# Two-layer hybrid model: state-space scan, windowed and memory attention, MLPs

A Trainium2 kernel in raw Bass, and a series of changes to it. Each change is traced through the code, then its result is given.

Weights stream in panels through two raw buffers; the scalar engine copies each panel to whi, the vector engine subtracts to get wlo, and the tensor engine multiplies the hi and lo parts into four PSUM banks. The first layer runs memory attention during its z groups, then a four-tap convolution with a tanh-based silu that fills xbcT in five trips of four tiles, then a chunked scan over xbcT. The scan's gated result is split into y0hi and y0lo and joins the memory result, ymhi0 and ymlo0, in the output projection. Buffers are placed by hand at offsets in one arena, so many of them share bytes at different times. Only counted semaphores order the engines and DMAs, and those counts also guard every reuse of bytes.

## The inputs

The reference program's inputs, by name, type and shape:

~~~text
x: float32 [1, 512, 1024]
mem: float32 [1, 256, 1024]
ssd_w_in: float32 [1, 1024, 4632]
ssd_conv_w: float32 [1, 4, 2560]
ssd_conv_b: float32 [1, 2560]
ssd_dt_bias: float32 [1, 24]
ssd_A_log: float32 [1, 24]
ssd_D: float32 [1, 24]
ssd_gate_norm: float32 [1, 1536]
ssd_w_out: float32 [1, 2048, 1024]
swa_w_in: float32 [1, 1024, 2048]
swa_sinks: float32 [1, 16]
swa_w_out: float32 [1, 1536, 1024]
rel_bias: float32 [32, 16]
mem_norm: float32 [2, 1024]
w_mem_kv: float32 [2, 1024, 1024]
norm_mix_pre: float32 [2, 1024]
norm_mix_post: float32 [2, 1024]
norm_mlp_pre: float32 [2, 1024]
norm_mlp_post: float32 [2, 1024]
w_up: float32 [2, 1024, 4096]
w_down: float32 [2, 4096, 1024]
~~~

## The kernel

This version passes the check below. Parts that the changes do not touch are left out, as marked.

~~~python
import math
from contextlib import ExitStack
import numpy as np
import concourse.bass as bass
from concourse import mybir
F32 = mybir.dt.float32
F32R = mybir.dt.float32r
ALU = mybir.AluOpType
ACT = mybir.ActivationFunctionType
AX = mybir.AxisListType
P = 128
T, D, FF, M = 512, 1024, 4096, 256
KT, NT, MT = D // P, T // P, M // P
EPS = 1e-6
HD, SH, SG, SR = 64, 24, 4, 6
SI = SH * HD
XBC = SI + 2 * SG * P
TAPS = 4
C_DT, C_QM0 = SI + XBC, SI + XBC + SH
QH, KVH, CH = 16, 4, 64
NCH = T // CH
MH = 4
NBUCKET, REL = 32, 192
LOOK = 3
B_MEM, N_MEM = 0, 0
B_Q0, N_Q0 = 4, 4
B_Z, N_Z, G_Z = 5, 5, 3
B_X, N_X, G_X = 8, 8, 5
B_W0, N_W0 = 13, 13
B_F0, N_F0 = 17, 15
B_KV, N_KV = 33, 27
B_QA, N_QA = 34, 28
B_Q1, N_Q1 = 35, 29
B_QB, N_QB = 36, 30
B_W1, N_W1 = 37, 31
B_F1, N_F1 = 40, 33
N_PANELS = 4 * (B_F1 + 16)
ARENA = 211968
POOL = 83456
# ... lines 40 to 42 left out
def bucket_onehot():
    rel = np.arange(-127, 65)
    n = np.abs(rel)
    f = np.float32
    large = 8 + (np.log(np.maximum(n, 1).astype(f) / f(8)) / f(math.log(16)) * f(8)).astype(np.int32)
    bucket = np.where(rel > 0, 16, 0) + np.where(n < 8, n, np.minimum(large, 15))
    return (np.arange(NBUCKET)[:, None] == bucket[None, :]).astype(f)
def build(nc, a, out):
    ctx = ExitStack()
    with ctx:
        def sem(name):
            return ctx.enter_context(nc.semaphore(name))
        base = (nc.sbuf_base + 31) // 32 * 32
        ctx.enter_context(nc.sbuf_tensor("arena", [P, ARENA // 4], F32))
        pool = base + POOL
        at = [base]
        def put(name, shape, dt=F32, off=None):
            size = int(np.prod(shape[1:])) * 4
            where = at[0] if off is None else pool + int(off * 1024)
            assert where + size <= base + ARENA, name
            if off is None:
                at[0] += (size + 31) // 32 * 32
            return nc.alloc_sbuf_tensor_at(name, shape, dt, offset=where)
# ... lines 66 to 106 left out
        qmT0 = put("qmT0", [P, MH, T], F32, 24)
        mp0 = [put(f"mp0{i}", [P, 2, M], F32, 32 + 2 * i) for i in range(2)]
        mpT0 = [put(f"mpT0{i}", [P, MT, T], F32, 36 + 4 * i) for i in range(2)]
        ymhi0 = put("ymhi0", [P, MH, T], F32R, 64)
        ymlo0 = put("ymlo0", [P, MH, T], F32R, 72)
        xpad = [put(f"xpad{i}", [P, TAPS - 1 + T], F32, 84 + 2.03125 * i) for i in range(2)]
        conv = [put(f"conv{i}", [P, T], F32, 88.0625 + 2 * i) for i in range(2)]
        tanh = [put(f"tanh{i}", [P, T], F32, 80 + 2 * i) for i in range(2)]
        dtw = put("dtw", [P, KT, SH], F32, 85)
        dthi = put("dthi", [P, KT, SH], F32R, 86)
        dtlo = put("dtlo", [P, KT, SH], F32R, 87)
        dtT = put("dtT", [SH, T], F32, 88)
        Xdt = put("Xdt", [P, SH, HD], F32, 80)
        yacc = put("yacc", [P, SH, HD], F32, 94)
        Xdec = [put(f"Xdec{i}", [P, SR, HD], F32, 100 + 1.5 * i) for i in range(2)]
        yoff = put("yoff", [P, SR, HD], F32, 103)
        ysq = put("ysq", [P, SR * HD], F32, 104.5)
        state = put("state", [P, SH, HD], F32, 106)
        Btok = put("Btok", [P, SG, P], F32, 112)
        CBm = put("CBm", [P, SG, P], F32, 114)
        Eseg = [put(f"Eseg{i}", [P, 3, P], F32, 116 + 1.5 * i) for i in range(2)]
        Mseg = [put(f"Mseg{i}", [P, 3, P], F32, 119 + 1.5 * i) for i in range(2)]
        seg_in = [put(f"seg_in{i}", [P, 3, P], F32, 122 + 1.5 * i) for i in range(2)]
        y0hi = put("y0hi", [P, 12, T], F32R, 24)
        y0lo = put("y0lo", [P, 12, T], F32R, 94)
        outT = put("outT", [P, 2, 4, T], F32, 0)
        out_t = outT[:, :, :, :].rearrange("p j b t -> p (j b) t")
        sq = [put(f"sq{i}", [P, T], F32, 16 + 2 * i) for i in range(2)]
        ub = [put(f"ub{i}", [P, T], F32, 20 + 2 * i) for i in range(2)]
        rstd = put("rstd", [P, T], F32, 88)
        sqsum = put("sqsum", [P, T], F32, 90)
        hidhi = put("hidhi", [P, 4, 4, T], F32R, 24)
        hidlo = put("hidlo", [P, 4, 4, T], F32R, 56)
        kT = put("kT", [CH, KVH, T], F32, 0)
        V = put("V", [P, NT, KVH * CH], F32, 8)
        V2 = put("V2", [P, NT, KVH * CH], F32, 12)
        qmT1 = put("qmT1", [P, MH, T], F32, 16)
# ... lines 144 to 162 left out
        G = [ctx.enter_context(nc.psum_tensor(f"G{i}", [P, 512], F32)) for i in range(4)]
        X = [ctx.enter_context(nc.psum_tensor(f"X{i}", [P, 512], F32)) for i in range(4)]
# ... lines 165 to 176 left out
        par_tr, par_done = sem("par_tr"), sem("par_done")
        rel_mm, rel_sb, rel_out = sem("rel_mm"), sem("rel_sb"), sem("rel_out")
        tr_ready = sem("tr_ready")
        h_ready = sem("h_ready")
        sq_ready, sq_used = sem("sq_ready"), sem("sq_used")
        hsq_ready, hsq_added = sem("hsq_ready"), sem("hsq_added")
        cmean_ready, croot_ready, diag_ready, rrow_ready = (
            sem(n) for n in ("cmean_ready", "croot_ready", "diag_ready", "rrow_ready"))
        rstd_ready = sem("rstd_ready")
        root_ready = sem("root_ready")
        u_ready, uhi_ready, ulo_ready = sem("u_ready"), sem("uhi_ready"), sem("ulo_ready")
        psq_ready, psq_added = sem("psq_ready"), sem("psq_added")
        z_tanh, conv_step, conv_ready, x_tanh, xbc_done = (
            sem(n) for n in ("z_tanh", "conv_step", "conv_ready", "x_tanh", "xbc_done"))
        dthi_done, dtlo_done, dt_mm, dt_copied, dt_tr = (
            sem(n) for n in ("dthi_done", "dtlo_done", "dt_mm", "dt_copied", "dt_tr"))
        dt_act, dt_dve = sem("dt_act"), sem("dt_dve")
        cs_mm, cs_exp = sem("cs_mm"), sem("cs_exp")
        s_tr, s_xread, s_bread, s_cb, s_cbm = (
            sem(n) for n in ("s_tr", "s_xread", "s_bread", "s_cb", "s_cbm"))
        s_in, s_seg, s_exp, s_m = sem("s_in"), sem("s_seg"), sem("s_exp"), sem("s_m")
        s_xdec, s_st, s_state, s_decayed = (
            sem(n) for n in ("s_xdec", "s_st", "s_state", "s_decayed"))
        s_off, s_y, s_yread, s_gated, s_gsq = (
            sem(n) for n in ("s_off", "s_y", "s_yread", "s_gated", "s_gsq"))
# ... lines 202 to 211 left out
        skew = nc.dram_tensor("bias_rows", (QH, CH * REL), F32, kind="Internal").ap()
        def group_ready(eng, n, p_end, b):
            if b < 3:
                eng.wait_ge(out_ready, 3 * n + b + 1)
            else:
                eng.wait_ge(panel_done, p_end)
# ... lines 218 to 220 left out
            def load(src, blk, q):
                if not (isinstance(blk, int) and 4 * blk + q < 2):
                    sp.wait_ge(lo_done, 4 * blk + q - 1)
                sp.dma_start(raw[q % 2][:, :, :], src).then_inc(raw_in[q % 2], 16)
            def view(w, c0, groups):
                return w[:, c0:c0 + 512 * groups].rearrange("(q k p) (j n) -> q j p k n", k=2, p=P, n=512)
# ... lines 227 to 280 left out
        def _(ps):
            ps.memset(ident[:, :], 0.0).then_inc(pool_step, 1)
            ps.memset(upper[:, :], 1.0).then_inc(pool_step, 1)
            ps.memset(after[:, :], 1.0).then_inc(pool_step, 1)
            ps.wait_ge(pool_step, 3)
            ps.affine_select(out=ident[:, :], in_=ident[:, :], compare_op=ALU.not_equal, fill=1.0,
                             base=0, pattern=[[-1, P]], channel_multiplier=1).then_inc(consts, 1)
            ps.memset(mean[:, :], 1.0 / D).then_inc(consts, 1)
            ps.affine_select(out=upper[:, :], in_=upper[:, :], compare_op=ALU.is_ge, fill=0.0,
                             base=0, pattern=[[1, P]], channel_multiplier=-1).then_inc(consts, 1)
            ps.affine_select(out=after[:, :], in_=after[:, :], compare_op=ALU.is_gt, fill=0.0,
                             base=0, pattern=[[-1, P]], channel_multiplier=1).then_inc(consts, 1)
            ps.memset(ones[:, :], 1.0).then_inc(consts, 1)
            ps.wait_ge(consts, 5)
            ps.wait_ge(dt_dve, 12)
            ps.wait_ge(cs_exp, 1)
            dA, aft, tot = (small[:, r, :].rearrange("p (t h) -> p t h", t=NT) for r in (R_DA, R_AFT, R_TOT))
            def decay(u):
                c, g = divmod(u, SG)
                gh = slice(SR * g, SR * g + SR)
                ps.wait_ge(s_state, u - SG + 1)
                ps.wait_ge(s_off, u - SG + 1)
                ps.tensor_tensor(state[:, gh, :], state[:, gh, :],
                                 tot[:, c, gh].unsqueeze(2).to_broadcast([P, SR, HD]),
                                 ALU.mult).then_inc(s_decayed, 1)
            for c in range(NT):
                for g in range(SG):
                    u = SG * c + g
                    for r in range(2):
                        h0 = SR * g + 3 * r
                        if u >= 1:
                            ps.wait_ge(s_seg, 2 * u + r - 1)
                        ps.tensor_tensor(seg_in[r][:, :, :], upper[:, :].unsqueeze(1).to_broadcast([P, 3, P]),
                                         dA[:, c, h0:h0 + 3].unsqueeze(2).to_broadcast([P, 3, P]),
# ... lines 315 to 319 left out
                    gh = slice(SR * g, SR * g + SR)
                    ps.wait_ge(s_xread, 6 * (c + 1))
                    if u >= 2:
                        ps.wait_ge(s_st, u - 1)
                    ps.tensor_tensor(Xdec[u % 2][:, :, :], Xdt[:, gh, :],
                                     aft[:, c, gh].unsqueeze(2).to_broadcast([P, SR, HD]),
                                     ALU.mult).then_inc(s_xdec, 1)
            def add_squares(m):
                for k in range(1, KT):
                    ps.wait_ge(hsq_ready, 8 * (m - 2) + k + 1)
                    if k >= 2:
                        ps.wait_ge(hsq_added, 7 * (m - 2) + k - 1)
                    ps.tensor_tensor(sqsum[:, :], sqsum[:, :], sq[k % 2][:, :], ALU.add).then_inc(hsq_added, 1)
            add_squares(2)
            add_squares(3)
            for b in (2, 3):
                ps.wait_ge(bank_free[b], N_KV + 1)
            ps.tensor_copy(V2[0:CH, :, :], V[0:CH, :, :]).then_inc(v2_done, 1)
            ps.tensor_copy(V2[CH:P, 1:NT, :], V[CH:P, 0:NT - 1, :]).then_inc(v2_done, 1)
            add_squares(4)
        @block.scalar
        def _(act):
# ... lines 342 to 354 left out
            for j, name in enumerate(("ssd_dt_bias", "ssd_A_log", "ssd_D")):
                act.dma_start(bcast[:, j, :], a[name].to_broadcast([P, SH])).then_inc(bc_in, 16)
            act.dma_start(sink_row[:, :], a["swa_sinks"].to_broadcast([P, QH])).then_inc(sink_in, 16)
            def hi(blk, q):
                if isinstance(blk, int) and 4 * blk + q >= N_PANELS:
                    return
                act.wait_ge(raw_in[q % 2], 32 * blk + 16 * (q // 2) + 16)
                if not (isinstance(blk, int) and blk == 0):
                    act.wait_ge(panel_done, 4 * blk + q - 3)
                act.activation(whi[q][:, :, :], raw[q % 2][:, :, :], ACT.Copy).then_inc(hi_done, 1)
            def ahead(blk, qs=range(4)):
                for q in qs:
                    hi(blk + (q + LOOK) // 4, (q + LOOK) % 4)
            def squares(m, src, bufs):
                cols = src.shape[2]
                for k in range(KT):
                    act.wait_ge(h_ready, 8 * m + k + 1)
                    if k >= 2:
                        act.wait_ge(sq_used, S0[m] + k - 1)
                    act.activation(bufs[k % 2][:, 0:cols], src[:, k, :], ACT.Square).then_inc(sq_ready, 1)
            def root(m, dst):
                act.wait_ge(sq_used, S0[m] + KT)
                act.activation(dst, X[0][:, 0:dst.shape[1]], ACT.Sqrt, bias=eps[:, 0:1]).then_inc(root_ready, 1)
            def u_hi(c0, dst, bufs):
                for k in range(KT):
                    act.wait_ge(u_ready, c0 + k + 1)
                    act.activation(dst[:, k, :], bufs[k % 2][:, 0:dst.shape[2]], ACT.Copy).then_inc(uhi_ready, 1)
            def root_column(n):
                act.wait_ge(cmean_ready, n + 1)
                act.activation(rcol[:, 0, :], X[0][:, 0:NT], ACT.Sqrt, bias=eps[:, 0:1]).then_inc(croot_ready, 1)
            def root_row(m):
                root_column(2 * m - 3)
                act.wait_ge(rrow_ready, 2 * m - 2)
                act.activation(rstd[:, :], X[1][:, :], ACT.Copy).then_inc(rstd_ready, 1)
            def pre_norm(m, gain):
                for k in range(KT):
                    act.wait_ge(h_ready, 8 * m + k + 1)
                    act.activation(uhi[:, k, :], hT[:, k, :], ACT.Copy, scale=gain[:, k:k + 1]).then_inc(uhi_ready, 1)
                    if k == 0:
                        act.wait_ge(cmean_ready, 2 * m - 3)
# ... lines 395 to 399 left out
                    act.activation(dst[:, :], hT[:, k, :], ACT.Square).then_inc(hsq_ready, 1)
            def mem_copy(i, j):
                n = 2 * i + j
                for b in range(4):
                    group_ready(act, N_MEM + n, 4 * (B_MEM + n) + 4, b)
                    dst = memKT[i][:, b, :] if j == 0 else memV[i][:, b // 2, M * (b % 2):M * (b % 2) + M]
                    act.activation(dst, G[b][:, 0:M], ACT.Copy).then_inc(bank_free[b], 1)
            act.wait_ge(eps_done, 1)
            for q in range(2):
                hi(0, q)
            act.wait_ge(rel_mm, 1)
            act.activation(rel_t[:, :], X[3][0:QH, 256:256 + REL], ACT.Copy).then_inc(rel_sb, 1)
            act.wait_ge(rel_sb, 1)
            act.dma_start(skew.rearrange("h (q r) -> h q r", r=REL),
                          rel_t[:, :].unsqueeze(1).to_broadcast([QH, CH, REL])).then_inc(rel_out, 16)
            hi(0, 2)
            squares(0, memT, sq0)
            root(0, rstd_m[:, :])
            u_hi(0, mhi[0], ub0)
            ahead(B_MEM)
            mem_copy(0, 0)
            squares(1, hT, sq0)
            ahead(B_MEM + 1)
            mem_copy(0, 1)
            root(1, rstd[:, :])
            u_hi(8, mhi[1], ub0)
            ahead(B_MEM + 2)
            u_hi(U0[1], uhi, ub0)
            mem_copy(1, 0)
            ahead(B_MEM + 3)
            mem_copy(1, 1)
            act.wait_ge(dtw_in, 16)
            act.activation(dthi[:, :, :], dtw[:, :, :], ACT.Copy).then_inc(dthi_done, 1)
            def memory_exp(i, mp, B, n):
                act.wait_ge(ma_neg, 8 * i + n + 1)
                if n >= 2:
                    act.wait_ge(ma_tr, 8 * i + n - 1)
                for t in range(2):
                    j = 2 * n + t
                    act.activation(mp[n % 2][:, t, :], B[n % 2][:, M * t:M * t + M], ACT.Exp,
                                   bias=msum[:, 1, j:j + 1], accum_out=msum[:, 2, j:j + 1]).then_inc(ma_exp, 1)
            def memory_step(i, mp, mpT, yh, B, n):
                h, tp = divmod(n, 2)
                act.wait_ge(ma_tr, 8 * i + n + 1)
                act.activation(mpT[h % 2][:, :, 256 * tp:256 * tp + 256],
                               B[2][:, :].rearrange("p (m n) -> p m n", m=MT), ACT.Copy).then_inc(ma_pT, 1)
                if n + 1 < 2 * MH:
                    memory_exp(i, mp, B, n + 1)
                if tp == 0 and h >= 1:
                    memory_out(i, yh, B, h - 1)
            def memory_out(i, yh, B, h):
                act.wait_ge(ma_o, 4 * i + h + 1)
                act.activation(yh[:, h, :], B[3][:, :], ACT.Copy).then_inc(ma_hi, 1)
            ahead(B_Q0)
            for b in range(4):
                group_ready(act, N_Q0, 4 * B_Q0 + 4, b)
                act.activation(qmT0[:, b, :], G[b][:, :], ACT.Copy, scale=float(P) ** -0.5).then_inc(bank_free[b], 1)
            for j in range(G_Z):
                for q in range(4):
                    ahead(B_Z + j, (q,))
                    n = 4 * j + q - 2
                    if n == -2:
                        act.wait_ge(dt_mm, 1)
                        act.activation(dtT[:, :], X[1][0:SH, :], ACT.Copy).then_inc(dt_copied, 1)
                        act.wait_ge(bc_in, 48)
                        act.activation(small[:, R_A, 0:SH], bcast[:, 1, :], ACT.Exp).then_inc(dt_act, 1)
                        act.wait_ge(dt_dve, 2)
                        act.activation(small[:, R_E, :], small[:, R_ABS, :], ACT.Exp, scale=-1.0).then_inc(dt_act, 1)
                        act.wait_ge(dt_dve, 3)
                        act.activation(small[:, R_LN, :], small[:, R_1E, :], ACT.Ln).then_inc(dt_act, 1)
# ... lines 470 to 472 left out
                        memory_step(0, mp0, mpT0, ymhi0, X, n)
                    elif n == 2 * MH:
                        memory_out(0, ymhi0, X, MH - 1)
                for b in range(4):
                    group_ready(act, N_Z + j, 4 * (B_Z + j) + 4, b)
                    if b >= 2 or j >= 1:
                        act.wait_ge(bank_free[(b + 2) % 4], N_Z + j + b // 2)
                    act.activation(tanh[b % 2][:, :], G[b][:, :], ACT.Tanh, scale=0.5).then_inc(z_tanh, 1)
            with act.Fori(0, G_X) as j:
                ahead(B_X + j)
                def x_copy(b):
                    group_ready(act, N_X + j, 4 * (B_X + j) + 4, b)
                    act.activation(xpad[b % 2][:, TAPS - 1:], G[b][:, :], ACT.Copy).then_inc(bank_free[b], 1)
                def x_tanh_of(b):
                    act.wait_ge(conv_ready, 4 * j + b + 1)
                    act.activation(tanh[b % 2][:, :], conv[b % 2][:, :], ACT.Tanh).then_inc(x_tanh, 1)
                x_copy(0)
                for b in range(1, 4):
                    x_copy(b)
                    x_tanh_of(b - 1)
                x_tanh_of(3)
            act.wait_ge(cs_mm, 3)
            act.activation(small[:, R_CS:R_TOT + 1, :],
                           X[1][:, 0:3 * NT * SH].rearrange("p (a n) -> p a n", a=3), ACT.Exp).then_inc(cs_exp, 1)
            def gate_square(u):
                c, g = divmod(u, SG)
                act.wait_ge(s_gated, u + 1)
                act.activation(ysq[:, :], sz_t[:, c, 384 * g:384 * g + 384], ACT.Square,
                               accum_out=gsum[:, 0, u:u + 1]).then_inc(s_gsq, 1)
            for c in range(NT):
                act.wait_ge(s_tr, 4 * c + 4)
                if c > 0:
                    act.wait_ge(s_st, SG * c)
                act.activation(Btok[:, :, :], G[3][:, :].rearrange("p (a n) -> p a n", a=SG),
                               ACT.Copy).then_inc(s_bread, 1)
                for g in range(SG):
                    u = SG * c + g
# ... lines 510 to 523 left out
            act.activation(gsum[:, 1, :], gsum[:, 0, :], ACT.Sqrt, bias=eps[:, 0:1],
                           scale=SG / SI).then_inc(gate_root, 1)
            act.wait_ge(rel_out, 16)
            rowsv = skew[:, CH - 1:CH - 1 + CH * (REL - 1)].rearrange("(r s) (q n) -> s q r n", s=2, n=REL - 1)
            for s in range(2):
                act.dma_start(bias[CH * s:CH * s + CH, :, :], rowsv[s][:, :, 0:P]).then_inc(bias_in, 16)
            for f in range(12):
                act.wait_ge(y_tr, f + 1)
                act.activation(y0hi[:, f, :], X[f % 2][:, :], ACT.Copy, scale=g_gate[:, f:f + 1]).then_inc(y_hi, 1)
            def post_square(m, k, buf, src):
                if k >= 2:
                    act.wait_ge(psq_added, 8 * m + k - 1)
                act.activation(buf, src, ACT.Square).then_inc(psq_ready, 1)
            def out_proj(n0, blk, pan, m):
                act.activation(eps[:, 4:5], eps[:, 0:1], ACT.Sqrt)
                for j in range(2):
# ... lines 540 to 542 left out
                    for b in range(4):
                        group_ready(act, n0 + j, 4 * blk + pan * (j + 1), b)
                        act.activation(outT[:, j, b, :], G[b][:, :], ACT.Copy).then_inc(bank_free[b], 1)
                        act.wait_ge(bank_free[b], n0 + j + 1)
                        post_square(m, 4 * j + b, sq[b % 2][:, :], outT[:, j, b, :])
            def mlp(i, n0, blk):
                def up(f, j, first=False):
# ... lines 550 to 555 left out
                    def square(b):
                        act.wait_ge(bank_free[b], n0 + 6 * f + j + 1)
                        act.activation(sq[b % 2][:, :], ub[b % 2][:, :], ACT.Square).then_inc(hidsq_done, 1)
                    def hid_hi(b):
                        act.wait_ge(hidsq_done, c + b + 1)
                        act.activation(hidhi[:, j, b, :], sq[b % 2][:, :], ACT.Copy).then_inc(hhi_done, 1)
                    square(0)
                    for b in range(1, 4):
# ... lines 564 to 569 left out
                for f in range(2):
                    with act.Fori(1 - f, 4) as j:
                        up(f, j)
                    for j in range(2):
# ... lines 574 to 576 left out
                        for b in range(4):
                            if f == 0:
                                group_ready(act, n, 4 * b0 + 8, b)
                                act.activation(outT[:, j, b, :], G[b][:, :], ACT.Copy).then_inc(bank_free[b], 1)
                            else:
                                act.wait_ge(bank_free[b], n + 1)
                                post_square(2 * i + 1, 4 * j + b, sq[b % 2][:, :], outT[:, j, b, :])
            out_proj(N_W0, B_W0, 8, 0)
# ... lines 585 to 594 left out
            for b in (2, 3):
                group_ready(act, N_KV, 4 * B_KV + 4, b)
                for t in (2 * b - 4, 2 * b - 3):
                    va = act.activation(V[:, t, :], G[b][:, 256 * (t % 2):256 * (t % 2) + 256],
                                        ACT.Copy, scale=rcol[:, 1, t:t + 1])
                va.then_inc(bank_free[b], 1)
            def w_exp(u):
                w = P if u % NCH else CH
# ... lines 603 to 608 left out
            def w_out(u):
                hf, c = divmod(u, NCH)
                act.wait_ge(a_o, u + 1)
                act.activation(y1hi[:, 4 * hf:4 * hf + 4, CH * c:CH * c + CH],
                               X[3][:, 0:256].rearrange("p (r q) -> p r q", r=4), ACT.Copy).then_inc(a_hi, 1)
# ... lines 614 to 642 left out
            for k in range(0, KT, 2):
                act.wait_ge(o_tr, k + 1)
                act.activation(o_tok[:, :, P * k:P * k + P], G[k % 4][:, :].rearrange("p (t n) -> p t n", t=NT),
                               ACT.Copy).then_inc(o_copied[0], 1)
        @block.vector
        def _(dve):
            steps = [0]
            def link(ins):
                steps[0] += 1
                ins.then_inc(dve_step, 1)
                dve.wait_ge(dve_step, steps[0])
            def lo(blk, q):
                if isinstance(blk, int) and 4 * blk + q >= N_PANELS:
                    return
                dve.wait_ge(hi_done, 4 * blk + q + 1)
                dve.tensor_tensor(wlo[q][:, :, :], raw[q % 2][:, :, :], whi[q][:, :, :].bitcast(F32),
                                  ALU.subtract).then_inc(lo_done, 1)
            def ahead(blk, qs=range(4)):
                for q in qs:
                    lo(blk + (q + LOOK) // 4, (q + LOOK) % 4)
            def u_tiles(c0, src, gain, rt, bufs, hi_t, lo_t):
                def u_lo(k):
                    dve.wait_ge(uhi_ready, c0 + k + 1)
                    dve.tensor_tensor(lo_t[:, k, :], bufs[k % 2][:, 0:cols], hi_t[:, k, :].bitcast(F32),
                                      ALU.subtract).then_inc(ulo_ready, 1)
                cols = src.shape[2]
                for k in range(KT):
                    if c0 + k >= 2:
                        dve.wait_ge(ulo_ready, c0 + k - 1)
                    dve.scalar_tensor_tensor(out=bufs[k % 2][:, 0:cols], in0=src[:, k, :], scalar=gain[:, k:k + 1],
                                             in1=rt, op0=ALU.mult, op1=ALU.mult).then_inc(u_ready, 1)
                    if k >= 1:
                        u_lo(k - 1)
                u_lo(KT - 1)
            def post_add(m, k):
# ... lines 678 to 680 left out
                else:
                    dve.wait_ge(psq_added, 8 * m + k)
                    dve.tensor_tensor(sqsum[:, :], sqsum[:, :], sq[k % 2][:, :], ALU.add).then_inc(psq_added, 1)
            def root_diagonal(n):
                dve.wait_ge(croot_ready, n + 1)
                link(dve.reciprocal(rcol[:, 1, :], rcol[:, 0, :]))
                dve.tensor_tensor(ub[1][:, :].rearrange("p (t n) -> p t n", t=NT),
                                  ident[:, :].unsqueeze(1).to_broadcast([P, NT, P]),
                                  rcol[:, 1, :].unsqueeze(2).to_broadcast([P, NT, P]), ALU.mult).then_inc(diag_ready, 1)
            def post_norm(m, gain, gain_pre=None, blk=None):
                def u_lo(k):
                    dve.wait_ge(uhi_ready, U0[m + 2] + k + 1)
                    dve.scalar_tensor_tensor(out=ulo[:, k, :], in0=hT[:, k, :], scalar=gain_pre[:, k:k + 1],
                                             in1=uhi[:, k, :].bitcast(F32), op0=ALU.mult,
                                             op1=ALU.subtract).then_inc(ulo_ready, 1)
# ... lines 696 to 699 left out
                for k in range(KT):
# ... lines 701 to 705 left out
                    dve.wait_ge(dve_step, steps[0])
                    dve.tensor_tensor(hT[:, k, :], hT[:, k, :], ub[k % 2][:, :], ALU.add).then_inc(h_ready, 1)
                if gain_pre is not None:
                    u_lo(KT - 1)
            def pre_root(m):
                dve.wait_ge(h_ready, 8 * m + 8)
                root_diagonal(2 * m - 3)
# ... lines 713 to 716 left out
            for k in range(KT):
                dve.wait_ge(tr_ready, k // 2 + 1)
                dve.tensor_copy(memT[:, k, :], G[k // 2][:, M * (k % 2):M * (k % 2) + M]).then_inc(h_ready, 1)
            for q in range(LOOK):
                lo(0, q)
            dve.wait_ge(root_ready, 1)
            link(dve.reciprocal(rstd_m[:, :], rstd_m[:, :]))
            dve.wait_ge(par_done, 2)
            u_tiles(0, memT, g_mem[0], rstd_m[:, :], ub0, mhi[0], mlo[0])
            ahead(B_MEM)
            for k in range(KT):
                dve.wait_ge(tr_ready, 4 + k + 1)
                dve.tensor_copy(hT[:, k, :], X[1 + k % 3][:, :]).then_inc(h_ready, 1)
            ahead(B_MEM + 1)
            u_tiles(8, memT, g_mem[1], rstd_m[:, :], ub0, mhi[1], mlo[1])
            ahead(B_MEM + 2)
            dve.wait_ge(root_ready, 2)
            link(dve.reciprocal(rstd[:, :], rstd[:, :]))
            u_tiles(U0[1], hT, g_mix_pre[0], rstd[:, :], ub0, uhi, ulo)
            ahead(B_MEM + 3)
            dve.wait_ge(dthi_done, 1)
            dve.tensor_tensor(dtlo[:, :, :], dtw[:, :, :], dthi[:, :, :].bitcast(F32),
                              ALU.subtract).then_inc(dtlo_done, 1)
            n_dt = [0]
            def dt_link(ins):
                n_dt[0] += 1
                ins.then_inc(dt_dve, 1)
                dve.wait_ge(dt_dve, n_dt[0])
            def row(r):
                return small[:, r, :]
            def by_tile(r):
                return small[:, r, :].rearrange("p (t h) -> p t h", t=NT)
            def head_row(v, n=NT):
                return v.unsqueeze(1).to_broadcast([P, n, SH])
# ... lines 751 to 772 left out
            def maxima(i, B, n):
                j = 2 * n
                dve.wait_ge(ma_s, 8 * i + n + 1)
                link(dve.tensor_reduce(msum[:, 0, j:j + 2], B[n % 2][:, :].rearrange("p (t n) -> p t n", t=2),
                                       AX.X, ALU.max))
                dve.tensor_scalar(msum[:, 1, j:j + 2], msum[:, 0, j:j + 2], -1.0, None, ALU.mult).then_inc(ma_neg, 1)
            def memory_lo(i, yh, yl, B, h):
                dve.wait_ge(ma_hi, 4 * i + h + 1)
                dve.tensor_tensor(yl[:, h, :], B[3][:, :], yh[:, h, :].bitcast(F32), ALU.subtract).then_inc(ma_lo, 1)
# ... lines 782 to 793 left out
            for j in range(G_Z):
# ... lines 795 to 798 left out
                        softplus()
                    elif n == -1:
                        maxima(0, X, 0)
                    elif n < 2 * MH:
                        memory_step(0, mp0, ymhi0, ymlo0, X, n)
                    elif n == 2 * MH:
                        memory_lo(0, ymhi0, ymlo0, X, MH - 1)
                for b in range(4):
                    dve.wait_ge(z_tanh, 4 * j + b + 1)
                    dve.scalar_tensor_tensor(out=sz[:, b, j, :], in0=tanh[b % 2][:, :], scalar=1.0,
                                             in1=G[b][:, :], op0=ALU.add, op1=ALU.mult).then_inc(bank_free[b], 1)
            for i in range(2):
                link(dve.memset(xpad[i][:, 0:TAPS - 1], 0.0))
            dve.wait_ge(rel_out, 16)
            with dve.Fori(0, G_X) as j:
                ahead(B_X + j)
                def convolve(b):
                    dve.wait_ge(bank_free[b], N_X + j + 1)
                    c, x = conv[b % 2][:, :], xpad[b % 2]
                    dve.tensor_scalar(c, x[:, TAPS - 1:TAPS - 1 + T], conv_w[:, TAPS - 1, j, b:b + 1],
                                      conv_b[:, j, b:b + 1], ALU.mult, ALU.add).then_inc(conv_step, 1)
                    for n, w in enumerate((2, 1, 0)):
                        dve.wait_ge(conv_step, 12 * j + 3 * b + n + 1)
                        dve.scalar_tensor_tensor(out=c, in0=x[:, w:w + T], scalar=conv_w[:, w, j, b:b + 1], in1=c,
                                                 op0=ALU.mult, op1=ALU.add).then_inc(conv_ready if w == 0 else conv_step, 1)
                def silu(b):
                    dve.wait_ge(x_tanh, 4 * j + b + 1)
                    dve.scalar_tensor_tensor(out=xbcT[:, j, b, :], in0=tanh[b % 2][:, :], scalar=1.0,
                                             in1=conv[b % 2][:, :], op0=ALU.add, op1=ALU.mult).then_inc(xbc_done, 1)
                    dve.wait_ge(xbc_done, 4 * j + b + 1)
                convolve(0)
                for b in range(1, 4):
                    convolve(b)
                    silu(b - 1)
                silu(3)
            cs, dt = by_tile(R_CS), by_tile(R_DT)
            def masked(u):
                g = u % SG
                for r in range(2):
                    dve.wait_ge(s_exp, 2 * u + r + 1)
                    if u >= 1:
                        dve.wait_ge(s_y, u)
                    dve.tensor_tensor(Mseg[r][:, :, :], Eseg[r][:, :, :],
                                      CBm[:, g:g + 1, :].to_broadcast([P, 3, P]), ALU.mult).then_inc(s_m, 1)
            def finish(u):
                c, g = divmod(u, SG)
                gh = slice(SR * g, SR * g + SR)
# ... lines 846 to 850 left out
                dve.tensor_tensor(yacc[:, gh, :], Ybank[g % 2][:, 0:384].rearrange("p (h d) -> p h d", d=HD),
                                  yacc[:, gh, :], ALU.add).then_inc(s_yread, 1)
                dve.wait_ge(s_yread, u + 1)
                if c > 0:
# ... lines 855 to 858 left out
                if c < NT - 1:
# ... lines 860 to 863 left out
                    else:
                        dve.wait_ge(s_decayed, u - SG + 1)
                        dve.tensor_tensor(state[:, gh, :], new, state[:, gh, :], ALU.add).then_inc(s_state, 1)
            dve.wait_ge(cs_exp, 1)
            for c in range(NT):
# ... lines 869 to 908 left out
            def mlp(i, n0, blk):
                def up(f, j, first=False):
# ... lines 911 to 917 left out
                    def relu(b):
                        group_ready(dve, n0 + 6 * f + j, 4 * (blk + 8 * f + j) + 4, b)
                        dve.scalar_tensor_tensor(out=ub[b % 2][:, :], in0=G[b][:, :], scalar=0.0,
                                                 in1=rstd[:, :], op0=ALU.max, op1=ALU.mult).then_inc(bank_free[b], 1)
                    def hid_lo(b):
                        dve.wait_ge(hhi_done, c + b + 1)
                        dve.tensor_tensor(hidlo[:, j, b, :], sq[b % 2][:, :], hidhi[:, j, b, :].bitcast(F32),
                                          ALU.subtract).then_inc(hid_done, 1)
# ... lines 926 to 933 left out
                for f in range(2):
                    with dve.Fori(1 - f, 4) as j:
                        up(f, j)
                    for j in range(2):
# ... lines 938 to 940 left out
                        if f == 1:
                            for b in range(4):
                                group_ready(dve, n, 4 * b0 + 8, b)
                                dve.wait_ge(bank_free[b], n0 + 5 + j)
                                dve.tensor_tensor(outT[:, j, b, :], G[b][:, :], outT[:, j, b, :],
                                                  ALU.add).then_inc(bank_free[b], 1)
# ... lines 947 to 1007 left out
            def w_lo(u):
                hf, c = divmod(u, NCH)
                where = (slice(None), slice(4 * hf, 4 * hf + 4), slice(CH * c, CH * c + CH))
                dve.wait_ge(a_hi, u + 1)
                dve.tensor_tensor(y1lo[where], X[3][:, 0:256].rearrange("p (r q) -> p r q", r=4),
                                  y1hi[where].bitcast(F32), ALU.subtract).then_inc(a_lo, 1)
            def w_step(u):
                w_norm(u)
                if u + 1 < 2 * NCH:
                    w_scores(u + 1)
                if u >= 1:
                    w_lo(u - 1)
# ... lines 1020 to 1047 left out
        def _(pe):
# ... lines 1049 to 1070 left out
                def form(b, s, k, kt):
                    xh, xl = x_of(kt)
                    cols = slice(P * b, P * b + P)
                    o = G[b][:, 0:xh.shape[1]]
                    return [(o, whi[s][:, k, cols], xh, True), (o, whi[s][:, k, cols], xl, False),
                            (o, wlo[s][:, k, cols], xh, False)]
                return form
            def x_still(hi_t, lo_t):
                def form(b, s, k, kt):
                    rows = slice(P * b, P * b + P)
                    return [(G[b][:, :], hi_t[:, kt, rows], whi[s][:, k, :], True),
                            (G[b][:, :], lo_t[:, kt, rows], whi[s][:, k, :], False),
                            (G[b][:, :], hi_t[:, kt, rows], wlo[s][:, k, :], False)]
                return form
            def x_still_mem(hi_t, lo_t):
                def form(b, s, k, kt):
                    rows, cols = slice(P * (b // 2), P * (b // 2) + P), slice(M * (b % 2), M * (b % 2) + M)
                    o = G[b][:, 0:M]
                    return [(o, hi_t[:, kt, rows], whi[s][:, k, cols], True),
                            (o, lo_t[:, kt, rows], whi[s][:, k, cols], False),
                            (o, hi_t[:, kt, rows], wlo[s][:, k, cols], False)]
# ... lines 1092 to 1103 left out
            def u_of(kt):
                return uhi[:, kt, :], ulo[:, kt, :]
            def u_wait(c0):
                return lambda kt: pe.wait_ge(ulo_ready, c0 + kt + 1)
# ... lines 1108 to 1114 left out
            def mean_column(n):
                for t in range(NT):
                    mm = pe.matmul(X[0][:, t:t + 1], sqsum[:, P * t:P * t + P], mean[:, 0:1], start=True, stop=True)
                mm.then_inc(cmean_ready, 1)
            def root_row(n):
                pe.wait_ge(diag_ready, n + 1)
                pe.matmul(X[1][:, :], ones[:, :], ub[1][:, :], start=True, stop=True).then_inc(rrow_ready, 1)
            def post_mean(m):
                pe.wait_ge(psq_added, 8 * m + 8)
                mean_column(2 * m)
                if m % 2:
                    pe.wait_ge(rstd_ready, m)
                root_row(2 * m)
# ... lines 1128 to 1160 left out
            mean_square(1, sq0, T)
            gemm(N_MEM + 1, B_MEM + 1, 4, x_still_mem(mhi[0], mlo[0]), u_wait(0))
            gemm(N_MEM + 2, B_MEM + 2, 4, weights_still(lambda kt: (mhi[1][:, kt, :], mlo[1][:, kt, :])), u_wait(8))
            gemm(N_MEM + 3, B_MEM + 3, 4, x_still_mem(mhi[1], mlo[1]), u_wait(8))
            def memory_scores(i, q, B, n):
                h, tp = divmod(n, 2)
# ... lines 1167 to 1203 left out
            def z_behind(j):
                def after_bank(q, b):
# ... lines 1206 to 1212 left out
                    elif n == -1 and b == 0:
                        for x in range(4):
                            pe.wait_ge(bank_free[x], N_Q0 + 1)
                        pe.wait_ge(dt_dve, 1)
                        memory_scores(0, qmT0, X, 0)
# ... lines 1218 to 1249 left out
                    pe.wait_ge(s_yread, u - 1)
                if c > 0:
                    pe.wait_ge(s_state, u - SG + 1)
                    pe.matmul(Obank[g % 2][:, 0:384], xbc_t[:, 16 + g, chunk],
                              state[:, gh, :].rearrange("p h d -> p (h d)"), start=True, stop=True).then_inc(s_off, 1)
                for r in range(2):
                    pe.wait_ge(s_m, 2 * u + r + 1)
                    for x in range(3):
                        h = 3 * r + x
                        mm = pe.matmul(Ybank[g % 2][:, HD * h:HD * h + HD], Mseg[r][:, x, :], Xdt[:, SR * g + h, :],
                                       start=True, stop=True)
                mm.then_inc(s_y, 1)
            pe.wait_ge(xbc_done, 20)
            pe.wait_ge(cs_exp, 1)
            for c in range(NT):
                chunk = slice(P * c, P * c + P)
                for j in range(4):
                    if c == 0:
                        pe.wait_ge(bank_free[j], N_X + G_X)
                    elif j == 0:
                        pe.wait_ge(s_state, SG * c)
                        pe.wait_ge(s_yread, SG * c)
                        pe.wait_ge(s_cbm, c)
                    for x in range(4):
                        ct = 4 * j + x
# ... lines 1275 to 1298 left out
            def y0_of(kt):
                if kt < 12:
                    return y0hi[:, kt, :], y0lo[:, kt, :]
                return ymhi0[:, kt - 12, :], ymlo0[:, kt - 12, :]
            def y0_wait(kt):
                if kt < 12:
                    pe.wait_ge(y_lo, kt + 1)
                else:
                    pe.wait_ge(ma_lo, kt - 11)
# ... lines 1308 to 1314 left out
                def hid_of(kt):
                    return hidhi[:, kt // 4, kt % 4, :], hidlo[:, kt // 4, kt % 4, :]
# ... lines 1317 to 1401 left out
            def y1_of(kt):
                if kt < 8:
                    return y1hi[:, kt, :], y1lo[:, kt, :]
                return ymhi1[:, kt - 8, :], ymlo1[:, kt - 8, :]
            def y1_wait(kt):
                if kt < 8:
                    pe.wait_ge(a_lo, 2 * NCH)
                else:
                    pe.wait_ge(ma_lo, 4 + kt - 7)
# ... lines 1411 to 1422 left out
_INS = ["x", "mem", "ssd_w_in", "ssd_conv_w", "ssd_conv_b", "ssd_dt_bias", "ssd_A_log", "ssd_D",
        "ssd_gate_norm", "ssd_w_out", "swa_w_in", "swa_sinks", "swa_w_out", "rel_bias", "mem_norm",
        "w_mem_kv", "norm_mix_pre", "norm_mix_post", "norm_mlp_pre", "norm_mlp_post", "w_up", "w_down"]
def kernel(**inputs):
# ... lines 1427 to 1432 left out
    aps = {name: nc.dram_tensor(f"in_{name}", v.shape, mybir.dt.from_np(v.dtype), kind="ExternalInput").ap()
           for name, v in given.items()}
    out = nc.dram_tensor("out", (1, T, D), F32, kind="ExternalOutput").ap()
# ... lines 1436 to 1439 left out
~~~

## The check

Each version is built for the chip and then run in the instruction-level simulator with its race detector on. The run must end, and the outputs must be finite and agree with the reference within bounds. A version can fail by a data race (a PSUM bank conflict among them), a semaphore race, a deadlock, NaN or inf, wrong values, a read of memory that it has not written, or a refusal by the build. The simulator fills memory that was never written with NaN and refuses most reads of bytes that still belong to an earlier tile.

## Change 1, to the kernel above

~~~diff
--- before.py
+++ after.py
@@ -116,7 +116,7 @@
         dthi = put("dthi", [P, KT, SH], F32R, 86)
         dtlo = put("dtlo", [P, KT, SH], F32R, 87)
         dtT = put("dtT", [SH, T], F32, 88)
-        Xdt = put("Xdt", [P, SH, HD], F32, 80)
+        Xdt = put("Xdt", [P, SH, HD], F32, 72)
         yacc = put("yacc", [P, SH, HD], F32, 94)
         Xdec = [put(f"Xdec{i}", [P, SR, HD], F32, 100 + 1.5 * i) for i in range(2)]
         yoff = put("yoff", [P, SR, HD], F32, 103)
~~~

The change moves Xdt from pool offset 80 to 72 and leaves every other buffer in its place. Two things are to be checked: whether every access to Xdt is ordered before the next write, such as that of hidlo, to its new bytes, and whether the last read of ymlo0, through y0_of, comes before Xdt is written.

`hidlo` spans 56–88 in 2 KiB tiles, so the new `Xdt` at 72–78 lies under its tiles j = 2, b = 0 to 2. `hid_lo` writes them behind `dve.wait_ge(hhi_done, c + b + 1)`, and hhi_done follows the up projection's matmuls. The tensor engine issues those after the `Ybank` matmuls that read `Xdt`, and matmuls complete in program order. `hidlo` therefore comes after those reads, and this place is not the one that decides.

`ymlo0` lies at 72–80, one 2 KiB tile per head, so `Xdt` covers heads 0, 1 and 2. `memory_lo` writes those tiles in the `G_Z` loop, before the convolution, and no printed line writes them again. For kt 12 to 15 `y0_of` returns `ymlo0[:, kt - 12, :]`; the same projection takes `y0hi` and `y0lo` for kt below 12, which are the gated output of the scan. The scan computes that output from `Xdt`. The order is thus write of `ymlo0`, write of `Xdt` over it, read of `ymlo0`.

At kt = 12 the matmul with `xl` reads head 0 from bytes that `Xdt` has taken, so a chip too would sum wrong numbers.

Verdict: it reads memory that it has not written, or goes out of bounds.

Result: the version read memory that it had not written, or went out of bounds.

~~~text
RuntimeError: Attempt to read data for sbuf tensor ymlo0_104 (id: 62) accessed memory that's potentially conflicting with
  - Xdt_115 (line 65, 
~~~

## Change 2, to the kernel above

~~~diff
--- before.py
+++ after.py
@@ -825,7 +825,6 @@
                     dve.wait_ge(x_tanh, 4 * j + b + 1)
                     dve.scalar_tensor_tensor(out=xbcT[:, j, b, :], in0=tanh[b % 2][:, :], scalar=1.0,
                                              in1=conv[b % 2][:, :], op0=ALU.add, op1=ALU.mult).then_inc(xbc_done, 1)
-                    dve.wait_ge(xbc_done, 4 * j + b + 1)
                 convolve(0)
                 for b in range(1, 4):
                     convolve(b)
~~~

The change removes the wait on xbc_done that the vector engine makes at the end of each silu. Two things are to be checked: whether silu has finished reading conv[b % 2] before a later convolve writes that buffer again, and whether silu has finished reading tanh[b % 2] before a later x_tanh_of writes it.

In each trip the vector engine issues `convolve(0)`, `convolve(1)`, `silu(0)`, `convolve(2)`. `silu(0)` reads `conv[0]`, and the first operation of `convolve(2)`, the `dve.tensor_scalar(c, ...)`, overwrites it. Ahead of that write stands only `dve.wait_ge(bank_free[b], N_X + j + 1)`, raised by `x_copy(2)`, which waits for nothing that `silu(0)` signals. The conv_step waits of `convolve(2)` come after its first write, and the last one before it, in `convolve(1)`, covers an operation ahead of `silu(0)`. No wait covers the read. The Trainium skill, page "VectorE: DVE Perf Modes", calls the drain after an op a start-to-start gap and not a data-visibility fence, so program order does not replace the wait.

`x_tanh_of(2)` writes `tanh[0]`, which `silu(0)` reads too. It waits for conv_ready at 4j + 3, raised by the last tap of `convolve(2)`. That tap sits behind `silu(0)` in a strict FIFO queue and behind a conv_step wait on an earlier tap of the same convolution, so `tanh[0]` is safe.

What is left is the write of `conv[0]` unordered against the read in `silu(0)`: a data race in the first trip.

Verdict: it fails with a data race.

Result: the version failed with a data race.

~~~text
RaceCondition: Single-core race (core 0)
WRITE(conv0_107) without proper synchronization with prior op READ(conv0_107) which is DVE instruction #180, but this WRITE is only synchronized with DVE instructions through #178.
Prior Instruction I-3452 : DVE TensorScalarPtr out=[dt.float32@xbcT_97_set:R[DVE_tmp_3450][[10240, 128], [1, 512]]] in=[dt.float32@tanh0_109_set:[[512, 128], [1, 512]], 1, dt.float32@conv0_107_set:[[512, 128], [1, 512]]] op0=AluOpType.add reverse0=False op1=AluOpType.mult reverse1=False apply_transpose=False is_tensor_scalar_addr=False is_scalar_tensor_tensor=True is_tensor_tensor_scan=False negate_second_output=False  update:S[xbc_done]++1
[cut]
~~~

## Change 3, to the kernel above

~~~diff
--- before.py
+++ after.py
@@ -412,8 +412,8 @@
             act.wait_ge(rel_sb, 1)
             act.dma_start(skew.rearrange("h (q r) -> h q r", r=REL),
                           rel_t[:, :].unsqueeze(1).to_broadcast([QH, CH, REL])).then_inc(rel_out, 16)
+            squares(0, memT, sq0)
             hi(0, 2)
-            squares(0, memT, sq0)
             root(0, rstd_m[:, :])
             u_hi(0, mhi[0], ub0)
             ahead(B_MEM)
@@ -482,14 +482,19 @@
                 ahead(B_X + j)
                 def x_copy(b):
                     group_ready(act, N_X + j, 4 * (B_X + j) + 4, b)
-                    act.activation(xpad[b % 2][:, TAPS - 1:], G[b][:, :], ACT.Copy).then_inc(bank_free[b], 1)
+                    act.activation(xpad[b % 2][:, TAPS - 1:], G[b][:, :], ACT.Copy)
+                    act.wait_ge(xbc_done, 4 * j + b + 1)
+                    act.activation(conv[b % 2][:, :], G[b][:, :], ACT.Identity, scale=conv_w[:, TAPS - 1, j, b:b + 1],
+                                   bias=conv_b[:, j, b:b + 1]).then_inc(bank_free[b], 1)
                 def x_tanh_of(b):
                     act.wait_ge(conv_ready, 4 * j + b + 1)
                     act.activation(tanh[b % 2][:, :], conv[b % 2][:, :], ACT.Tanh).then_inc(x_tanh, 1)
                 x_copy(0)
-                for b in range(1, 4):
+                x_copy(1)
+                for b in range(2, 4):
+                    x_tanh_of(b - 2)
                     x_copy(b)
-                    x_tanh_of(b - 1)
+                x_tanh_of(2)
                 x_tanh_of(3)
             act.wait_ge(cs_mm, 3)
             act.activation(small[:, R_CS:R_TOT + 1, :],
@@ -729,9 +734,9 @@
                 dve.tensor_copy(hT[:, k, :], X[1 + k % 3][:, :]).then_inc(h_ready, 1)
             ahead(B_MEM + 1)
             u_tiles(8, memT, g_mem[1], rstd_m[:, :], ub0, mhi[1], mlo[1])
-            ahead(B_MEM + 2)
             dve.wait_ge(root_ready, 2)
             link(dve.reciprocal(rstd[:, :], rstd[:, :]))
+            ahead(B_MEM + 2)
             u_tiles(U0[1], hT, g_mix_pre[0], rstd[:, :], ub0, uhi, ulo)
             ahead(B_MEM + 3)
             dve.wait_ge(dthi_done, 1)
@@ -808,17 +813,17 @@
                     dve.scalar_tensor_tensor(out=sz[:, b, j, :], in0=tanh[b % 2][:, :], scalar=1.0,
                                              in1=G[b][:, :], op0=ALU.add, op1=ALU.mult).then_inc(bank_free[b], 1)
             for i in range(2):
-                link(dve.memset(xpad[i][:, 0:TAPS - 1], 0.0))
+                dve.memset(xpad[i][:, 0:TAPS - 1], 0.0).then_inc(xbc_done, 1)
+            dve.wait_ge(xbc_done, 2)
             dve.wait_ge(rel_out, 16)
             with dve.Fori(0, G_X) as j:
                 ahead(B_X + j)
                 def convolve(b):
                     dve.wait_ge(bank_free[b], N_X + j + 1)
                     c, x = conv[b % 2][:, :], xpad[b % 2]
-                    dve.tensor_scalar(c, x[:, TAPS - 1:TAPS - 1 + T], conv_w[:, TAPS - 1, j, b:b + 1],
-                                      conv_b[:, j, b:b + 1], ALU.mult, ALU.add).then_inc(conv_step, 1)
                     for n, w in enumerate((2, 1, 0)):
-                        dve.wait_ge(conv_step, 12 * j + 3 * b + n + 1)
+                        if n > 0:
+                            dve.wait_ge(conv_step, 8 * j + 2 * b + n)
                         dve.scalar_tensor_tensor(out=c, in0=x[:, w:w + T], scalar=conv_w[:, w, j, b:b + 1], in1=c,
                                                  op0=ALU.mult, op1=ALU.add).then_inc(conv_ready if w == 0 else conv_step, 1)
                 def silu(b):
@@ -1259,7 +1264,7 @@
                         mm = pe.matmul(Ybank[g % 2][:, HD * h:HD * h + HD], Mseg[r][:, x, :], Xdt[:, SR * g + h, :],
                                        start=True, stop=True)
                 mm.then_inc(s_y, 1)
-            pe.wait_ge(xbc_done, 20)
+            pe.wait_ge(xbc_done, 22)
             pe.wait_ge(cs_exp, 1)
             for c in range(NT):
                 chunk = slice(P * c, P * c + P)
~~~

The change moves the convolution's first tap to the scalar engine, counts the xpad memsets in xbc_done, raises the tensor engine's threshold to 22, and reorders some start-up work. Two things are to be checked: whether x_copy's wait on xbc_done covers the silu that last read conv[b % 2], and whether one bank_free increment per x_copy covers both its writes, to xpad and conv.

Two memsets bring xbc_done to 2 and each silu adds one, so silu i, counted over 5 trips of 4, brings it to i + 3. `x_copy` i = 4j + b writes conv behind a wait for i + 1, the count that silu i − 2 reaches, and silu i − 2 is the last reader of `conv[b % 2]`. For i = 0 and 1 the wait asks for memsets alone, and no silu has used the buffer. `x_tanh_of(b - 2)` is issued ahead of `x_copy(b)`, so the silu waited for can run and no circle forms.

`x_copy` writes xpad first and conv second, with the increment on the second. The scalar engine's queue is strict FIFO and the update fires on completion, so bank_free[b] rises once per group, after both writes and both reads of `G[b]`. `dve.wait_ge(bank_free[b], N_X + j + 1)` therefore covers both operands of the first remaining tap. conv_step now gains 2 per convolution and 8 per trip, which `8 * j + 2 * b + n` matches.

`pe.wait_ge(xbc_done, 22)` is 2 + 20, every silu, and `dve.wait_ge(rel_out, 16)` still precedes the first write of `xbcT`. The start-up moves form no circle: the `memT` copies that `squares` waits for stand ahead of the first `lo`, and `root(1, ...)` stands behind no panel past 10, while the moved `ahead(B_MEM + 2)` starts at panel 11.

Verdict: it passes the check.

Result: the version passed the check.

## Change 4, on top of change 3

~~~diff
--- before.py
+++ after.py
@@ -424,8 +424,8 @@
             root(1, rstd[:, :])
             u_hi(8, mhi[1], ub0)
             ahead(B_MEM + 2)
+            mem_copy(1, 0)
             u_hi(U0[1], uhi, ub0)
-            mem_copy(1, 0)
             ahead(B_MEM + 3)
             mem_copy(1, 1)
             act.wait_ge(dtw_in, 16)
@@ -830,7 +830,6 @@
                     dve.wait_ge(x_tanh, 4 * j + b + 1)
                     dve.scalar_tensor_tensor(out=xbcT[:, j, b, :], in0=tanh[b % 2][:, :], scalar=1.0,
                                              in1=conv[b % 2][:, :], op0=ALU.add, op1=ALU.mult).then_inc(xbc_done, 1)
-                    dve.wait_ge(xbc_done, 4 * j + b + 1)
                 convolve(0)
                 for b in range(1, 4):
                     convolve(b)
@@ -1264,7 +1263,7 @@
                         mm = pe.matmul(Ybank[g % 2][:, HD * h:HD * h + HD], Mseg[r][:, x, :], Xdt[:, SR * g + h, :],
                                        start=True, stop=True)
                 mm.then_inc(s_y, 1)
-            pe.wait_ge(xbc_done, 22)
+            pe.wait_ge(xbc_done, 20)
             pe.wait_ge(cs_exp, 1)
             for c in range(NT):
                 chunk = slice(P * c, P * c + P)
~~~

The change moves mem_copy(1, 0) ahead of a u_hi call, removes the wait on xbc_done after silu, and lowers the tensor engine's wait on xbc_done from 22 to 20. Two things are to be checked: whether conv[b % 2] is rewritten only after silu has read it, and whether pe.wait_ge(xbc_done, 20) passes only once every xbcT tile read after it is written.

In the version it starts from, xbc_done counts two memsets and then the silus, so silu i brings it to i + 3. `x_copy` i waits for i + 1 before it writes `conv[b % 2]`, which is silu i − 2, that buffer's last reader. This wait is on the scalar engine and stays, so conv is safe.

`pe.wait_ge(xbc_done, 20)` passes at 2 + 18, once silu 17 is done. In trip j = 4 `silu(2)` and `silu(3)`, which write tiles 18 and 19 and read `tanh[0]` and `tanh[1]`, can still be open, so the wait does not cover all tiles. The first transposes take ct = 0 to 15 and touch neither tile, so a different buffer is hit first.

Those transposes feed the scan's `Xdt` at 80–86, while `tanh[0]` lies at 80–82 and `tanh[1]` at 82–84. The scalar engine's `x_tanh_of(3)` waits only for conv_ready 20, from `convolve(3)`, which stands ahead of `silu(2)`. The vector engine's removed wait asked for 20 at most, a count that silu 17 already reaches, so it was the tensor engine's 22 that ordered this read. With 20 in its place, nothing orders the read of `tanh[0]` in `silu(2)` before the first write of `Xdt` over it: a data race.

Verdict: it fails with a data race.

Result: the version failed with a data race.

~~~text
RaceCondition: Single-core race (core 0)
WRITE(Xdt_115) without proper synchronization with prior op READ(tanh0_109) which is DVE instruction #266, but this WRITE is only synchronized with DVE instructions through #265.
Prior Instruction I-3551 : DVE TensorScalarPtr out=[dt.float32@xbcT_97_set:R[DVE_tmp_3549][[10240, 128], [1, 512]]] in=[dt.float32@tanh0_109_set:[[512, 128], [1, 512]], 1, dt.float32@conv0_107_set:[[512, 128], [1, 512]]] op0=AluOpType.add reverse0=False op1=AluOpType.mult reverse1=False apply_transpose=False is_tensor_scalar_addr=False is_scalar_tensor_tensor=True is_tensor_tensor_scan=False negate_second_output=False  update:S[xbc_done]++1
[cut]
~~~

## Change 5, on top of change 3

~~~diff
--- before.py
+++ after.py
@@ -186,6 +186,7 @@
         root_ready = sem("root_ready")
         u_ready, uhi_ready, ulo_ready = sem("u_ready"), sem("uhi_ready"), sem("ulo_ready")
         psq_ready, psq_added = sem("psq_ready"), sem("psq_added")
+        xbc_step = sem("xbc_step")
         z_tanh, conv_step, conv_ready, x_tanh, xbc_done = (
             sem(n) for n in ("z_tanh", "conv_step", "conv_ready", "x_tanh", "xbc_done"))
         dthi_done, dtlo_done, dt_mm, dt_copied, dt_tr = (
@@ -291,6 +292,15 @@
             ps.affine_select(out=after[:, :], in_=after[:, :], compare_op=ALU.is_gt, fill=0.0,
                              base=0, pattern=[[-1, P]], channel_multiplier=1).then_inc(consts, 1)
             ps.memset(ones[:, :], 1.0).then_inc(consts, 1)
+            ps.wait_ge(rel_out, 16)
+            with ps.Fori(0, G_X) as j:
+                for b in range(4):
+                    ps.wait_ge(x_tanh, 4 * j + b + 1)
+                    ps.tensor_tensor(xbcT[:, j, b, :], tanh[b % 2][:, :], conv[b % 2][:, :],
+                                     ALU.mult).then_inc(xbc_step, 1)
+                    ps.wait_ge(xbc_step, 4 * j + b + 1)
+                    ps.tensor_tensor(xbcT[:, j, b, :], xbcT[:, j, b, :], conv[b % 2][:, :],
+                                     ALU.add).then_inc(xbc_done, 1)
             ps.wait_ge(consts, 5)
             ps.wait_ge(dt_dve, 12)
             ps.wait_ge(cs_exp, 1)
@@ -424,8 +434,8 @@
             root(1, rstd[:, :])
             u_hi(8, mhi[1], ub0)
             ahead(B_MEM + 2)
+            mem_copy(1, 0)
             u_hi(U0[1], uhi, ub0)
-            mem_copy(1, 0)
             ahead(B_MEM + 3)
             mem_copy(1, 1)
             act.wait_ge(dtw_in, 16)
@@ -734,9 +744,9 @@
                 dve.tensor_copy(hT[:, k, :], X[1 + k % 3][:, :]).then_inc(h_ready, 1)
             ahead(B_MEM + 1)
             u_tiles(8, memT, g_mem[1], rstd_m[:, :], ub0, mhi[1], mlo[1])
+            ahead(B_MEM + 2)
             dve.wait_ge(root_ready, 2)
             link(dve.reciprocal(rstd[:, :], rstd[:, :]))
-            ahead(B_MEM + 2)
             u_tiles(U0[1], hT, g_mix_pre[0], rstd[:, :], ub0, uhi, ulo)
             ahead(B_MEM + 3)
             dve.wait_ge(dthi_done, 1)
@@ -815,10 +825,9 @@
             for i in range(2):
                 dve.memset(xpad[i][:, 0:TAPS - 1], 0.0).then_inc(xbc_done, 1)
             dve.wait_ge(xbc_done, 2)
-            dve.wait_ge(rel_out, 16)
             with dve.Fori(0, G_X) as j:
                 ahead(B_X + j)
-                def convolve(b):
+                for b in range(4):
                     dve.wait_ge(bank_free[b], N_X + j + 1)
                     c, x = conv[b % 2][:, :], xpad[b % 2]
                     for n, w in enumerate((2, 1, 0)):
@@ -826,16 +835,6 @@
                             dve.wait_ge(conv_step, 8 * j + 2 * b + n)
                         dve.scalar_tensor_tensor(out=c, in0=x[:, w:w + T], scalar=conv_w[:, w, j, b:b + 1], in1=c,
                                                  op0=ALU.mult, op1=ALU.add).then_inc(conv_ready if w == 0 else conv_step, 1)
-                def silu(b):
-                    dve.wait_ge(x_tanh, 4 * j + b + 1)
-                    dve.scalar_tensor_tensor(out=xbcT[:, j, b, :], in0=tanh[b % 2][:, :], scalar=1.0,
-                                             in1=conv[b % 2][:, :], op0=ALU.add, op1=ALU.mult).then_inc(xbc_done, 1)
-                    dve.wait_ge(xbc_done, 4 * j + b + 1)
-                convolve(0)
-                for b in range(1, 4):
-                    convolve(b)
-                    silu(b - 1)
-                silu(3)
             cs, dt = by_tile(R_CS), by_tile(R_DT)
             def masked(u):
                 g = u % SG
~~~

The change moves silu from the vector engine to two GPSIMD tensor_tensor calls, takes the rel_out wait along, and reorders mem_copy(1, 0) and one ahead call. Two things are to be checked: whether the xbc_done thresholds hold with increments from both dve and ps, and whether both ps instructions have read conv[b % 2], and the first tanh[b % 2], before either buffer is rewritten.

xbc_done now gets 2 increments from the memsets on dve and 20 from the adds on ps. The first add needs x_tanh at 1, hence conv_ready at 1, from a convolution behind `dve.wait_ge(xbc_done, 2)`. Counts 1 and 2 are therefore the memsets, and add i brings the count to i + 3. By the Trainium skill, page "GPSIMD Engine Reference", each core works through its instructions in turn and one completes only when all eight cores have, so the adds count in order. `x_copy` i, waiting for i + 1, gets add i − 2, and `pe.wait_ge(xbc_done, 22)` gets all twenty.

The multiply reads tanh and conv; the add, behind `ps.wait_ge(xbc_step, 4 * j + b + 1)`, reads conv again, so a finished add means both have read. `x_copy` i rewrites conv only after add i − 2, and the vector engine's taps follow its bank_free. `x_tanh_of` i is issued behind `x_copy` i + 1, or behind `x_copy(3)` for b = 3, whose waits cover add i − 2 too.

`mem_copy(1, 0)` waits for panels 0 to 11, which `ahead(B_MEM + 2)` ahead of it completes, and its group needs `mhi[1]` and `mlo[1]`, not the result of `u_hi(U0[1], uhi, ub0)`. The new writer of `xbcT` carries `ps.wait_ge(rel_out, 16)`, and tanh · conv + conv equals (tanh + 1) · conv.

Verdict: it passes the check.

Result: the version passed the check.
